# A change to a kernel

A Trainium2 kernel in raw Bass. Each change is traced through the code before it is run; then its result is given, and at the end why.

## The inputs

From the reference program:

~~~python
D_MODEL = 1024
BATCH = 1
SEQ = 256
DEPTH = 2
N_EVEN = (DEPTH + 1) // 2
N_ODD = DEPTH // 2
D_FF = 2816
N_MOD = 9
EPS = 1e-6
ATT_HEADS = 4
ATT_QK_DIM = 64
ATT_V_DIM = 2 * ATT_QK_DIM
QK_COLS = ATT_HEADS * 2 * ATT_QK_DIM
ATT_WIDTH = ATT_HEADS * ATT_V_DIM
Q_BLOCK = 128
POOL_WINDOWS = (2, 4, 8, 16)
POOL_GROUPS = len(POOL_WINDOWS)
POOL_WIDTH = D_MODEL // 2
POOL_GROUP_DIM = POOL_WIDTH // POOL_GROUPS
AB_IN_WIDTH = 2 * QK_COLS + ATT_WIDTH + POOL_WIDTH
MIX_WIDTH = ATT_WIDTH + POOL_WIDTH
CONV_WIDTH = D_MODEL
CONV_K = 3
DEPTH_2 = 1
ROPE_THETA = 500000.0
NORM_EPS = 1e-6
MLA_HEADS = 8
MLA_NOPE = 64
MLA_ROPE = 32
MLA_V = 64
KV_LORA = 4 * MLA_V
Q_LORA = 3 * KV_LORA
ATTN_Q_BLOCK = 128
MOBA_HEADS = 8
MOBA_HD = 64
MOBA_ROT = MOBA_HD // 4
MOBA_BLOCK = 256
MOBA_TOPK = 3
MOBA_Q_CHUNK = 32
N_GROUPS = 4
EXPERTS_PER_GROUP = 8
N_EXPERTS = N_GROUPS * EXPERTS_PER_GROUP
EXPERT_TOPK = 2
EXPERT_FF = 256
EXPERT_BLOCK = 256
IN_WIDTH = sum(IN_SPLITS)
def setup_inputs(seed=0):
    out = dict(first_inputs(seed))
    for name, value in second_inputs(seed + 1).items():
        if name != "x":
            out[name + "_2"] = value
    return out
def setup_inputs(seed=0):
    import zlib
    import numpy as np
    out = dict(_drawn_inputs(seed))
    spreads = {}
    factors = {'qk_norm_g': 3.026,
     'lambda_q1': 8.0,
     'attn_norm_2': 8.0,
     'q_norm_2': 8.0,
     'kv_norm_2': 8.0,
     'ffn_norm_2': 4.344,
     'b_router_group_2': 7.728,
     'b_router_expert_2': 8.0,
     'final_norm_2': 2.805}
    for name, (base, spread) in spreads.items():
        noise = np.random.default_rng([zlib.crc32(name.encode()), seed]).standard_normal(out[name].shape)
        drawn = base * np.exp(spread * noise) if base else spread * noise
        out[name] = jnp.asarray(drawn.astype(out[name].dtype))
    for name, factor in factors.items():
        out[name] = (out[name] * factor).astype(out[name].dtype)
    return out
~~~

## The kernel

This version passes the check below. Parts that the changes do not touch are left out, as marked.

~~~python
from contextlib import ExitStack
import numpy as np
import concourse.bass as bass
from concourse import mybir
F32 = mybir.dt.float32
F32R = mybir.dt.float32r
ALU = mybir.AluOpType
ACT = mybir.ActivationFunctionType
AX_X = mybir.AxisListType.X
P = 128
T = 256
D = 1024
KT = D // P
F = 2816
CH = 256
NCH = F // CH
NE = 32
NQ = NE // 4
SLOTS = 32
# ... lines 20 to 23 left out
NMOD = 9
# ... lines 25 to 28 left out
UW = 2048
TQ = T // 4
# ... lines 31 to 88 left out
        half = rot // 2
# ... lines 90 to 113 left out
ROWS = {}
# ... lines 115 to 117 left out
    ROWS[_name] = (_n, _k)
    _n += _k
NROWS = _n
def build(nc, a, const_dram, out):
    first, widths, chunk0 = slot_plan()
    const_np, const_at = constants()
    late_at = const_at["before"][0]
    ctx = ExitStack()
    with ctx:
# ... lines 127 to 133 left out
        def sem(name):
            if name not in sem_of:
                sem_of[name] = ctx.enter_context(nc.semaphore(name))
            return sem_of[name]
        raw = [sb(f"raw{s}", [P, UW]) for s in range(3)]
        whi = [sb(f"whi{s}", [P, UW], F32R) for s in range(3)]
        wlo = [sb(f"wlo{s}", [P, UW], F32R) for s in range(3)]
        ada_raw = sb("ada_raw", [P, 2, UW])
# ... lines 142 to 145 left out
        mhi = sb("mhi", [P, KT, T], F32R)
        mlo = sb("mlo", [P, KT, T], F32R)
# ... lines 148 to 158 left out
        cst = sb("cst", [P, late_at])
        zeros = sb("zeros", [P, P], F32R)
        vcols = sb("vcols", [P, NROWS])
        bada = sb("bada", [P, 2 * NMOD * KT])
        modv = sb("modv", [P, 2 * NMOD * KT])
        adarow = sb("adarow", [P, T])
        cact = sb("cact", [P, KT])
        gmod = sb("gmod", [P, KT])
        ghalf = sb("ghalf", [P, KT])
        lam = sb("lam", [P, 8])
# ... lines 169 to 177 left out
        spare = [sb(f"spare{i}", [P, UW]) for i in range(2)]
        def c_(name, rows=slice(0, P)):
            o, n = const_at[name]
            return cst[rows, o:o + n] if o < late_at else late[rows, o - late_at:o - late_at + n]
        def col(name, k=0, n=1):
            o, _ = ROWS[name]
            return vcols[:, o + k:o + k + n]
        def mod(layer, v, k=None):
            o = (layer * NMOD + v) * KT
            return modv[:, o:o + KT] if k is None else modv[:, o + k:o + k + 1]
# ... lines 188 to 207 left out
        vrows = ar(2048, P)
        brows = arena[0:72, 2048 + P:2048 + 3 * P].rearrange("p (l n) -> p l n", l=2)
# ... lines 210 to 221 left out
        def plain_over(under, column=0):
            return nc.alloc_sbuf_tensor_at(f"plain_{under}_{column}", [P, UW], F32, offset=offset_of[under] + 4 * column)[:, :]
# ... lines 224 to 232 left out
        GATE, UP, DOWN = 0, 1, 2
        split_area = {name: plain_over(name) for name in ("whi0", "wlo0", "whi1", "wlo1", "whi2", "wlo2")}
# ... lines 235 to 266 left out
        ps = ctx.enter_context(nc.psum_tensor("ps", [P, 8, 512], F32))
# ... lines 268 to 281 left out
        landed = [sem(f"landed{s}") for s in range(3)]
# ... lines 283 to 290 stand in the diff
        class Tally:
# ... lines 292 to 296 left out
        def query_rs(i):
            h, half = divmod(i, 2)
# ... lines 299 to 308 stand in the diff
            return w[:, bass.ds(c * n, n)].rearrange("(k p) n -> p k n", p=P)
        def unit_source(stage, u):
            if stage == "mix0":
                if u < 8:
                    return kxn(a["w_in_ab"][0], (0, 512, 1536, 1792, 256, 768, 1024, 1280)[u], 256)
# ... lines 314 to 329 left out
            if u < 24:
                return kxn(w, C_GA + (u - 16) * 256, 256)
            if u < 28:
                return kxn(a[("w_o_mla_2", "w_o_moba_2")[u % 2]][0], ((u - 24) // 2) * 512, 512)
            return kxn(a["w_out_2"][0], (u - 28) * 256, 256)
        @block.sync
# ... lines 336 to 363 stand in the diff
                    sp.wait_ge(ada_used[i], n)
                rows_ = a["w_ada"][layer][r * 256:(r + 1) * 256, :]
                src = rows_[:, bass.ds(v * D, D)] if not isinstance(v, int) else rows_[:, v * D:(v + 1) * D]
                sp.dma_start(ada_raw[:, i, :].rearrange("p (k n) -> p k n", k=2),
                             src.rearrange("(k p) n -> p k n", p=P)).then_inc(ada_landed[i], 16)
            last_down = []
            def load(s, n, src, width=UW):
                if s == 2 and last_down:
                    load_last = last_down.pop()
                    load_last()
                if not isinstance(n, int) or n > 0:
                    sp.wait_ge(split[s], n)
                k = src.shape[1]
                sp.dma_start(raw[s][:, 0:width].rearrange("p (k n) -> p k n", k=k), src).then_inc(landed[s], 16)
# ... lines 378 to 380 left out
            def chunk_loads(stage, wg, wu, wd, ada=None):
# ... lines 382 to 385 left out
                def down(c):
# ... lines 387 to 410 left out
                for c in range(2 * looped + 1, NCH - 1):
# ... lines 412 to 414 left out
                    down(c)
                last_down.append(lambda: down(NCH - 1))
            ADA_BEHIND = {1: (7, (0, 1)), 5: (7, (2, 3))}
# ... lines 418 to 428 stand in the diff
                small(wrout[:, :, NG + EG * g:NG + EG * g + EG],
                      a["w_router_expert_2"][0, g].rearrange("(k p) e -> p k e", p=P))
            small(brout[:, 0:NG], a["b_router_group_2"].to_broadcast([P, NG]))
            small(brout[:, NG:NG + NE], a["b_router_expert_2"].rearrange("l g e -> l (g e)").to_broadcast([P, NE]))
            small(gdeal[:, :], a["ffn_norm_2"][0].rearrange("(p k) -> p k", p=P))
            def dense(stage, layer, j, ada):
                wg, wu, wd = a["ffn_wg"][layer, j], a["ffn_wu"][layer, j], a["ffn_wd"][layer, j]
                def down(c):
# ... lines 437 to 450 left out
            def expert_load(q, kind, j, e=None, row=None):
                e = 4 * q + j if e is None else e
                w = (a["w_exp_gate_2"], a["w_exp_up_2"], a["w_exp_down_2"])[kind]
                w = w[0, e] if isinstance(e, int) else w[0, bass.ds(e, 1)].rearrange("e k n -> (e k) n")
                w = w.rearrange("(p k) n -> p k n", p=P)
# ... lines 456 to 462 stand in the diff
                    expert_load(0, GATE, u // 2 - 10)
            sp.wait_ge(sem("o_split"), 8)
# ... lines 465 to 467 left out
            sp.wait_ge(split[2], n_loads[2])
            expert_load(0, UP, 0)
            sp.wait_ge(sem("mixed"), 2)
# ... lines 471 to 474 left out
            sp.wait_ge(sem("mixed_split"), 2)
            expert_load(0, UP, 3)
            sp.wait_ge(split[0], n_loads[0])
            expert_load(0, DOWN, 0)
            sp.wait_ge(split[1], n_loads[1])
            expert_load(0, DOWN, 1)
            sp.wait_ge(used[2], n_loads[2])
            expert_load(0, DOWN, 2)
            expert_load(0, DOWN, 3)
            sp.wait_ge(used[0], n_loads[0])
            expert_load(1, GATE, 0)
            expert_load(1, GATE, 1)
# ... lines 487 to 501 stand in the diff
            sp.wait_ge(sem("overflow_known"), 1)
            has_spill = sp.value_load(overflow[0:1, 0:1], min_val=0, max_val=1)
            with sp.If(has_spill > 0):
                with sp.Fori(0, NE) as e:
                    for kind in (GATE, UP, DOWN):
                        sp.wait_ge(expert_used[kind], e + NQ)
                        expert_load(NQ, kind, 0, e)
            for t in range(2):
                for half in range(2):
                    sp.wait_ge(sem(("out_early", "out_late")[half]), t + 1)
                    sp.dma_start(out[0, t * P:(t + 1) * P, half * 512:(half + 1) * 512],
                                 token_half(xout, t, half)).then_inc(sem("out_stored"), 16)
            sp.wait_ge(sem("out_stored"), 64)
        @block.gpsimd
        def _(pool):
# ... lines 517 to 522 left out
            pool.memset(zeros[:, :].bitcast(F32), 0.0).then_inc(sem("zeros_ready"), 1)
# ... lines 524 to 528 left out
            src, dst = pool_in, pool_a
            for g, w in enumerate((2, 4, 8, 16)):
                h = w // 2
                link(pool.tensor_tensor(dst[:, g:4, 16:PADT], src[:, g:4, 16:PADT], src[:, g:4, 16 - h:PADT - h], ALU.add))
                o, _ = const_at["inv_count"]
# ... lines 534 to 540 left out
                if g == 0:
                    src, dst = pool_a, pool_b
                else:
                    src, dst = dst, src
        @block.tensor
        def _(pe):
# ... lines 547 to 559 left out
            turn = [0, 0, 0]
            def slot_ready(s):
                turn[s] += 1
                pe.wait_ge(split[s], turn[s])
            def feature_major(s, outs, nk, m, xh, xl, k0_=0, step=None, ready=None):
                cols = widths[s][turn[s] - 1] // nk
# ... lines 566 to 575 left out
            def both_parts(s, k, m):
                o = ps[:, m, :]
# ... lines 578 to 584 stand in the diff
                                 start, k == KT - 1, shared=True)
                for k in range(KT):
                    wait("h_ready")
                    for m in range(2):
                        mm = both_parts(0, k, m) if summed else product(0, k, m, k == 0 and m == 0)
# ... lines 590 to 595 stand in the diff
            def first_units(freed_by):
                slot_ready(0)
                own(0)
                first_two(second=lambda: (slot_ready(1), own(1)))
# ... lines 600 to 615 left out
            def token_major(stage, u, freed_by):
# ... lines 617 to 626 left out
                        pe.matmul(o, hhi[:, k, tt], wl[:, k, :], start=False, stop=False)
                        mm = pe.matmul(o, hlo[:, k, tt], wh[:, k, :], start=False, stop=(k == KT - 1))
# ... lines 629 to 635 stand in the diff
                                      xin[:, t, k * P:(k + 1) * P], ident)
                if k % 2:
                    mm.then_inc(sem("xT_ready"), 1)
            wait("rows_landed", 16 * 17)
# ... lines 640 to 644 left out
            pe.matmul(ps[:, 7, 400:402], ones, lam[:, 0:2], start=True, stop=True).then_inc(sem("lam_sum"), 1)
# ... lines 646 to 650 left out
            def zeros_into(o, n):
                for _ in range(n):
                    pe.matmul(o, zeros[:, :], zeros[:, :].rearrange("p (o n) -> p o n", o=1).to_broadcast([P, 2, P]),
                              start=True, stop=True, skip_group_check=True)
# ... lines 655 to 663 left out
            def norm_sums(vectors, fill):
# ... lines 665 to 677 left out
                pe.wait_ge(sem("mod_ready"), vectors)
                wait("norm_rs")
                for j in range(4):
                    mm = pe.matmul(ps[:, 6, T + j * TQ:T + (j + 1) * TQ], ident[:, 32 * j:32 * j + 1].to_broadcast([P, P]), rstd[:, 0:TQ],
                                   start=True, stop=True)
                mm.then_inc(sem("norm_spread"), 1)
                freed[6] = (sem("t_ready"), KT * norms[0])
# ... lines 685 to 691 stand in the diff
                for kk in range(2):
                    k = 2 * r + kk
                    for j in range(4):
                        mm = pe.matmul(ps[32 * j:32 * j + 32, 6, 0:T], cact[:, k:k + 1].to_broadcast([P, 32]),
                                       ada_raw[:, i, kk * D + j * T:kk * D + (j + 1) * T],
                                       start=(k == 0), stop=(k == KT - 1))
                mm.then_inc(ada_used[i], 1)
            def ada_turn(v):
# ... lines 700 to 702 left out
                mm.then_inc(sem("adacol_ready"), 1)
                if isinstance(v, int):
                    freed[6] = (sem("mod_ready"), v + 1)
            def ada_reduce(v, n):
                pe.wait_ge(ada_used[1], v * 2 + 2)
                pe.wait_ge(sem("mod_ready"), v)
                for j in range(4):
                    mm = pe.matmul(ps[32 * j:32 * j + 32, 6, 0:T], ones[:, 0:32], adasum[:, j * T:(j + 1) * T],
                                   start=True, stop=True)
                mm.then_inc(sem("ada_reduced"), 1)
# ... lines 713 to 728 stand in the diff
                def gate(c):
                    pe.wait_ge(split[0], c + b0[0] + 1)
                    pe.wait_ge(sem("gate_summed"), c + ch)
# ... lines 732 to 735 left out
                def up(c):
                    pe.wait_ge(split[1], c + b0[1] + 1)
                    if not (isinstance(c, int) and c + ch == 0):
                        pe.wait_ge(sem("hid_done"), c + ch)
# ... lines 740 to 748 left out
                def down(c, parity, last=False):
# ... lines 750 to 753 left out
                    pe.wait_ge(sem("hid_split"), c + ch + 1)
                    wh = whi[2][:, :].rearrange("p (k n) -> p k n", k=2)
                    wl = wlo[2][:, :].rearrange("p (k n) -> p k n", k=2)
                    for m in range(KT):
                        if last and m == 4:
                            pe.wait_ge(split[2], c + b0[2] + 1)
# ... lines 760 to 770 left out
                pe.wait_ge(split[0], b0[0] + 1)
                own(7)
# ... lines 773 to 782 stand in the diff
                        gate(c + 1)
                        up(c + 1)
# ... lines 785 to 797 left out
                        pair(i)
# ... lines 799 to 805 stand in the diff
                for i in sources:
# ... lines 807 to 849 left out
            def diff_scores(h):
                for half in range(2):
                    rows = slice(64 * half, 64 * half + 64)
# ... lines 853 to 973 left out
            def rope(r):
# ... lines 975 to 979 left out
                elif r < 5:
                    src = q0[:, 2 * (r - 1):2 * r, :] if r < 3 else k0[:, 2 * (r - 3):2 * (r - 2), :]
# ... lines 982 to 1143 left out
            def gather(r, columns_):
                for part in (htok_hi, htok_lo):
                    if r == 0:
                        wait("htok_high" if part is htok_hi else "htok_split", 4)
                    for i in range(4):
# ... lines 1149 to 1155 left out
                                mm = pe.matmul(ps[:, 2 + i, (k % 2) * T:(k % 2 + 1) * T], part[:, t, k * P:(k + 1) * P], pick[:, t, columns_],
                                               start=(part is htok_hi and t == 0 and k % 2 == 0), stop=(part is htok_lo and t == 1), skip_group_check=True)
# ... lines 1158 to 1165 stand in the diff
                for k in range(KT):
                    if q == 0 and kind == GATE and k % 2 == 0:
                        pe.wait_ge(sem(("gathered_act", "gathered_dve")[k // 2 % 2]), k // 4 + 1)
                    for j in range(4):
                        sl = slice(SLOTS * j, SLOTS * (j + 1))
                        mm = pe.matmul(ps[sl, kind, 0:CH], h[:, k, sl], expert_w(q, kind, j)[:, k * CH:(k + 1) * CH],
                                       start=(k == 0), stop=(k == KT - 1))
                mm.then_inc(expert_used[kind], 1)
# ... lines 1174 to 1178 left out
            def out_of_hidden(q):
                pe.wait_ge(sem("moe_hidT"), q + 1)
                if q:
                    pe.wait_ge(sem("y_split"), 2 * q)
                last = q == NQ - 1
# ... lines 1184 to 1194 stand in the diff
                                           start=(k == 0), stop=(k == 1), skip_group_check=True)
                        if (k, n) == (1, 0):
# ... lines 1197 to 1199 left out
                mm.then_inc(expert_used[DOWN], 1)
            def scatter(q):
                for pr in range(4):
# ... lines 1203 to 1208 left out
                    if q == NQ - 1:
                        mm.then_inc(sem("summed"), 1)
# ... lines 1211 to 1261 left out
            with pe.If(has_spill > 0):
                pe.wait_ge(sem("x_added"), 4)
                pe.wait_ge(sem("whole_pick"), 1)
                gather(4, slice(0, T))
                pe.wait_ge(sem("gathered_act"), 10)
                pe.wait_ge(sem("gathered_dve"), 10)
                for b in range(2, 6):
# ... lines 1269 to 1275 stand in the diff
                                mm = pe.matmul(ps[:, t, kind * CH:(kind + 1) * CH], h_slots[0][:, k, t * P:(t + 1) * P],
                                               expert_w(NQ, kind, 0)[:, k * CH:(k + 1) * CH], start=(k == 0), stop=(k == KT - 1))
                        mm.then_inc(expert_used[kind], 1)
                    pe.wait_ge(sem("moe_hidden"), e + (NQ + 1))
                    for t in range(2):
                        for k in range(2):
# ... lines 1282 to 1288 stand in the diff
                            mm = pe.matmul(ps[:, 2 + pr, :], hidT2[:, t, k, :], expert_w(NQ, DOWN, 0)[:, k * D + half * 512:k * D + (half + 1) * 512],
                                           start=False, stop=False, skip_group_check=True)
                    mm.then_inc(expert_used[DOWN], 1)
        @block.scalar
        def _(act):
            wait = Tally(act)
            turn = [0, 0, 0]
            def split_high(s, n, width=UW):
                act.wait_ge(landed[s], (n + 1) * 16)
                if not isinstance(n, int) or n > 0:
                    act.wait_ge(used[s], n)
                act.activation(whi[s][:, 0:width], raw[s][:, 0:width], ACT.Copy).then_inc(high[s], 1)
            def refill(s):
                n = turn[s]
                if n < len(widths[s]):
                    split_high(s, n, widths[s][n])
                    turn[s] += 1
            def copy(o, i, scale=1.0):
                return act.activation(o, i, ACT.Copy, scale=scale)
            def norm(slots=(), width=TQ):
                if stats[0]:
                    act.wait_ge(sem("table_in"), stats[0])
                stats[0] += 1
                act.activation(lam[:, 6:7], eps, ACT.Sqrt).then_inc(sem("table_in"), 1)
                for pr in range(4):
                    if pr < len(slots):
                        refill(slots[pr])
                    wait("x_ready")
                    act.activation(hf[:, 2 * pr:2 * pr + 2, :], xT[:, 2 * pr:2 * pr + 2, :], ACT.Square).then_inc(sem("sq_ready"), 1)
                roots(D, width)
            def roots(width, n, b=7, o=0):
                wait("stat_ready")
                act.activation(root[:, o:o + n], ps[:, b, 0:n], ACT.Sqrt, bias=eps[:, 0:1], scale=1.0 / width).then_inc(sem("stat_read"), 1)
            def norm_high(shift):
                for k in range(KT):
                    wait("t_ready")
                    if shift is None:
                        copy(hhi[:, k, :], hf[:, k, :]).then_inc(sem("h_high"), 1)
                    else:
# ... lines 1328 to 1341 stand in the diff
                def gate_low_part(c):
                    act.wait_ge(used[0], c + b0[0] + 1)
                    if not (isinstance(c, int) and c + ch == 0):
                        act.wait_ge(sem("hid_done"), c + ch)
                    copy(silu.rearrange("p (m t) -> p m t", m=2), ps[:, 0:2, T:2 * T]).then_inc(sem("gate_low"), 1)
                def gate(c):
                    act.wait_ge(sem("gate_summed"), c + ch + 1)
                    act.activation(silu[:, :], silu[:, :], ACT.Silu).then_inc(sem("silu_done"), 1)
                def high_hidden(c, parity):
                    act.wait_ge(sem("hid_done"), c + ch + 1)
                    if not (isinstance(c, int) and c < 2):
                        act.wait_ge(used[2], c + b0[2] - 1)
                    act.activation(hidhi[parity][:, :, :], hid[:, :].rearrange("p (k t) -> p k t", k=2), ACT.Copy).then_inc(sem("hid_high"), 1)
                def last_halves():
                    n = b0[2] + count - 1
                    act.wait_ge(landed[2], (n + 1) * 16)
                    act.wait_ge(sem("down_half"), ch + count - 1 - CHUNKED.index(stage))
                    act.activation(columns(whi[2], 0), columns(raw[2], 0), ACT.Copy).then_inc(sem("last_high"), 1)
# ... lines 1360 to 1480 left out
            def latent_high(j):
                wait("latent_normed")
                sl = slice(0, 6) if j == 0 else slice(6, 8)
# ... lines 1484 to 1560 left out
            for piece in range(3):
                wait("x_turned")
                for t in range(2):
                    src = ps[:, 4 + t, :] if piece == 0 else ps[:, 5 + piece, t * T:(t + 1) * T]
# ... lines 1565 to 1656 left out
        def _(dve):
            wait = Tally(dve)
            turn = [0, 0, 0]
# ... lines 1660 to 1668 left out
            def refill(s):
                n = turn[s]
                if n < len(widths[s]):
                    split_low(s, n, widths[s][n])
                    turn[s] += 1
# ... lines 1674 to 1676 left out
            dve.memset(vrows[:, :], 0.0).then_inc(sem("rows_cleared"), 1)
# ... lines 1678 to 1683 left out
            link(dve.tensor_scalar(col("subln"), col("subln"), 1.0 - LAM_INIT, None, ALU.mult))
            dve.tensor_scalar(col("lam", 0), col("lam", 0), 1.0, None, ALU.mult).then_inc(sem("vcols_done"), 1)
            dve.wait_ge(sem("vcols_done"), 1)
            link(dve.tensor_tensor(lam[:, 0:1], col("lam", 0), col("lam", 1), ALU.mult))
            dve.tensor_tensor(lam[:, 1:2], col("lam", 2), col("lam", 3), ALU.mult).then_inc(sem("lam_prod"), 1)
# ... lines 1689 to 1691 left out
            def ada_rows(v):
                dve.wait_ge(ada_used[1], v * 2 + 2)
                dve.tensor_copy(adarow[:, :], ps[:, 6, 0:T]).then_inc(sem("adarow_ready"), 1)
            def ada_sum_rows(n):
                dve.wait_ge(sem("ada_reduced"), n + 1)
                dve.tensor_copy(adarow[:, :], ps[:, 6, 0:T]).then_inc(sem("adarow_ready"), 1)
# ... lines 1698 to 1704 stand in the diff
                        if kk:
                            dve.wait_ge(sem("ada_step"), n * 4 + (r + 1))
                        elif r:
                            dve.wait_ge(ada_used[1 - i], v * 2 + ((r - 1) // 2 + 1))
# ... lines 1709 to 1712 left out
                        ins.then_inc(ada_used[i] if kk else sem("ada_step"), 1)
            def ada_mod(v):
                dve.wait_ge(sem("adacol_ready"), v + 1)
                src = ps[:, 6, T:2 * T].rearrange("p (b j r) -> p j b r", b=2, j=4)[:, :, :, 0]
                sl = bass.ds(v * KT, KT) if not isinstance(v, int) else slice(v * KT, (v + 1) * KT)
                dve.tensor_tensor(modv[:, sl].rearrange("p (j b) -> p j b", j=4), src,
                                  bada[:, sl].rearrange("p (j b) -> p j b", j=4), ALU.add).then_inc(sem("mod_ready"), 1)
# ... lines 1720 to 1733 stand in the diff
                    gain = gmod
                factor = rstd[:, 0:T]
                if not inverted:
                    wait("stat_read")
                    dve.reciprocal(rstd[:, 0:TQ], root[:, 0:TQ]).then_inc(sem("norm_rs"), 1)
                    if slot is not None:
                        refill(slot)
                    wait("norm_spread")
                    factor = ps[:, 6, T:2 * T]
                def scaled(k):
                    stt(hf[:, k, :], xT[:, k, :], gain[:, k:k + 1], factor, ALU.mult, ALU.mult).then_inc(sem("t_ready"), 1)
                def low(k):
                    wait("h_high")
                    if shift is None:
                        ins = dve.tensor_tensor(hlo[:, k, :], hf[:, k, :], hhi[:, k, :].bitcast(F32), ALU.subtract)
                    else:
                        ins = stt(hlo[:, k, :], hf[:, k, :], shift[:, k:k + 1], hhi[:, k, :].bitcast(F32), ALU.add, ALU.subtract)
# ... lines 1751 to 1763 stand in the diff
                def gate_sum(c):
                    dve.wait_ge(sem("gate_low"), c + ch + 1)
                    low = silu.rearrange("p (m t) -> p m t", m=2)
                    dve.tensor_tensor(low, ps[:, 0:2, 0:T], low, ALU.add).then_inc(sem("gate_summed"), 1)
                def hidden(c, parity):
                    dve.wait_ge(sem("silu_done"), c + ch + 1)
                    dve.wait_ge(used[1], c + b0[1] + 1)
                    dve.tensor_tensor(hid[:, :], silu[:, :], ps[:, 7, :], ALU.mult).then_inc(sem("hid_done"), 1)
                def hidden_low(c, parity):
                    dve.wait_ge(sem("hid_high"), c + ch + 1)
                    dve.tensor_tensor(hidlo[parity][:, :, :], hid[:, :].rearrange("p (k t) -> p k t", k=2),
                                      hidhi[parity][:, :, :].bitcast(F32), ALU.subtract).then_inc(sem("hid_split"), 1)
                def last_halves():
                    wait("last_high")
                    dve.tensor_tensor(columns(wlo[2], 0), columns(raw[2], 0), columns(whi[2], 0).bitcast(F32),
                                      ALU.subtract).then_inc(sem("last_split"), 1)
                    dve.wait_ge(high[2], b0[2] + count)
                    dve.tensor_tensor(columns(wlo[2], 1), columns(raw[2], 1), columns(whi[2], 1).bitcast(F32),
                                      ALU.subtract).then_inc(split[2], 1)
# ... lines 1783 to 1824 left out
            def add_output(stage, scale=None, half=False, vectors=0):
                if half:
                    dve.wait_ge(sem("mod_ready"), vectors)
                    link(dve.tensor_scalar(ghalf[:, :], scale, 0.5, None, ALU.mult))
                    scale = ghalf
                for k in range(KT):
                    src = ps[:, 2 + k // 2, (k % 2) * T:(k % 2 + 1) * T]
# ... lines 1832 to 1873 left out
                stt(dst, dst, col("subln"), ps[:, 7, :].rearrange("p (n t) -> p n t", n=2), ALU.mult, ALU.mult).then_inc(sem("o_normed"), 1)
# ... lines 1875 to 1984 left out
            def rope(r):
# ... lines 1986 to 1989 left out
                if r == 0:
                    rows = slice(64, 96)
# ... lines 1992 to 1997 left out
                if r < 5:
                    rows, c, s = slice(0, P), cos_b, sin_b
                    x = q0[:, 2 * (r - 1):2 * r, :] if r < 3 else k0[:, 2 * (r - 3):2 * (r - 2), :]
                else:
                    rows, c, s = slice(64, 96), cos_a, sin_a
# ... lines 2003 to 2008 left out
            def latent(j):
                wait("stat_read")
                sl = slice(j * T, (j + 1) * T)
# ... lines 2012 to 2016 left out
            def latent_low(j):
                wait("latent_high")
                sl = slice(0, 6) if j == 0 else slice(6, 8)
# ... lines 2020 to 2063 left out
            for j in range(2):
# ... lines 2065 to 2067 left out
                for which in range(2):
# ... lines 2069 to 2073 left out
                    src = ps[:, banks[which]:banks[which] + 2, :].rearrange("p b (n t) -> p (b n) t", n=2)
# ... lines 2075 to 2237 left out
def kernel(**inputs):
# ... lines 2239 to 2246 left out
    table, _ = constants()
    arrays["const_dram"] = table
    const_dram = nc.dram_tensor("const_dram", table.shape, F32, kind="ExternalInput").ap()
# ... lines 2250 to 2253 left out
~~~

## The check

Each version is built for the chip and then run in the instruction-level simulator with its race detector on. The run must end, and the outputs must be finite and agree with the reference within bounds. A version can fail by a data race, a semaphore race, a deadlock, NaN or inf, wrong values, a read of memory that it has not written, or a refusal by the build. The simulator fills memory that was never written with NaN and refuses most reads of bytes that still belong to an earlier tile.

## Change 1, to the kernel above

~~~diff
--- before.py
+++ after.py
@@ -283,8 +283,8 @@
         high = [sem(f"high{s}") for s in range(3)]
         split = [sem(f"split{s}") for s in range(3)]
         used = [sem(f"used{s}") for s in range(3)]
-        expert_landed = [[sem(f"{kind}_landed{j}") for j in range(4)] for kind in ("gate", "up", "down")]
-        last_row_landed = [sem(f"last_row_landed{j}") for j in range(4)]
+        expert_landed = [sem(f"{kind}_landed") for kind in ("gate", "up", "down")]
+        last_row_landed = sem("last_row_landed")
         expert_used = [sem(f"{kind}_used") for kind in ("gate", "up", "down")]
         ada_landed = [sem(f"ada_landed{i}") for i in range(2)]
         ada_used = [sem(f"ada_used{i}") for i in range(2)]
@@ -299,10 +299,15 @@
             o = 16 * (h // 2) + 4 * (h % 2) + half
             return col_rs[:, o:o + 3:2]
         weighed = {"ffn0": 0, "ffn1": 5, "ffn2": 10}
+        FIRST_VECTORS = (1, 0)
+        first_landed = [sem(f"first_landed{i}") for i in range(8)]
+        def first_place(n, r):
+            return (ada_raw[:, 0, :], ada_raw[:, 1, :], spare[0][:, :], spare[1][:, :],
+                    split_area["whi2"], split_area["wlo2"], plain_over("mhi"), plain_over("mlo"))[4 * n + r]
         n_loads = [len(w) for w in widths]
         block = ctx.enter_context(nc.Block())
-        def columns(t, half):
-            return t[:, :].rearrange("p (k n) -> p k n", k=2)[:, :, half * UW // 4:(half + 1) * UW // 4]
+        def columns(t, half, k=2):
+            return t[:, :].rearrange("p (k n) -> p k n", k=k)[:, :, half * UW // (2 * k):(half + 1) * UW // (2 * k)]
         def kxn(w, c0, n):
             return w[:, c0:c0 + n].rearrange("(k p) n -> p k n", p=P)
         def dyn(w, c, n=CH):
@@ -336,28 +341,8 @@
         def _(sp):
             def small(dst, src, name="small_landed"):
                 sp.dma_start(dst, src).then_inc(sem(name), 16)
+            small(cst[:, 0:2 * P], const_dram[:, 0:2 * P], "ident_landed")
             small(xin, a["x"][0].rearrange("(t p) d -> p t d", p=P), "x_landed")
-            small(cst[:, :], const_dram[:, 0:late_at], "const_landed")
-            sp.wait_ge(sem("rows_cleared"), 1)
-            def rows(name, src, cols=slice(0, P)):
-                o, n = ROWS[name]
-                small(vrows[o:o + n, cols], src, "rows_landed")
-            rows("c", a["c"].rearrange("a (k p) -> (a k) p", p=P))
-            rows("norm_g", a["norm_g"].rearrange("l n (k p) -> (l n k) p", p=P))
-            rows("conv_w", a["conv_w"].rearrange("l n (k p) -> (l n k) p", p=P))
-            rows("pool_scale", a["pool_scale"].rearrange("l (k p) -> (l k) p", p=P))
-            rows("attn_norm", a["attn_norm_2"].rearrange("l (k p) -> (l k) p", p=P))
-            rows("q_norm", a["q_norm_2"].rearrange("l (k p) -> (l k) p", p=P))
-            rows("kv_norm", a["kv_norm_2"].rearrange("l (k p) -> (l k) p", p=P))
-            rows("ffn_norm", a["ffn_norm_2"].rearrange("l (k p) -> (l k) p", p=P))
-            rows("final_norm", a["final_norm_2"].rearrange("(k p) -> k p", p=P))
-            rows("subln", a["subln_g"])
-            for half in range(2):
-                rows("qk_g", a["qk_norm_g"][0], slice(64 * half, 64 * half + 64))
-            o, _ = ROWS["lam"]
-            for i, name in enumerate(("lambda_q1", "lambda_k1", "lambda_q2", "lambda_k2")):
-                small(vrows[o + i:o + i + 1, 0:64], a[name], "rows_landed")
-            small(brows[:, :, :], a["b_ada"].rearrange("l (r p) -> r l p", p=P), "rows_landed")
             def ada_load(layer, v, r, n):
                 i = r % 2
                 if not isinstance(n, int) or n > 0:
@@ -418,11 +403,18 @@
             def vector_loads(v, quarters=(0, 1, 2, 3)):
                 for r in quarters:
                     ada_load(v // NMOD, v % NMOD, r, 2 * v + r // 2)
-            for v in range(2):
-                vector_loads(v, (0, 1))
-                load(v, 0, kxn((a["ffn_wg"], a["ffn_wu"])[v][0, 0], 0, CH))
-                vector_loads(v, (2, 3))
+            def first_load(n, r):
+                rows_ = a["w_ada"][0][r * 256:(r + 1) * 256, FIRST_VECTORS[n] * D:(FIRST_VECTORS[n] + 1) * D]
+                sp.dma_start(first_place(n, r).rearrange("p (k n) -> p k n", k=2),
+                             rows_.rearrange("(k p) n -> p k n", p=P)).then_inc(first_landed[4 * n + r], 16)
+            for n in range(2):
+                for r in range(4):
+                    first_load(n, r)
+                if n == 0:
+                    load(0, 0, kxn(a["ffn_wg"][0, 0], 0, CH))
+            load(1, 0, kxn(a["ffn_wu"][0, 0], 0, CH))
             load(2, 0, a["ffn_wd"][0, 0][0:CH, :].rearrange("(k p) n -> p k n", p=P))
+            small(cst[:, 2 * P:], const_dram[:, 2 * P:late_at], "const_landed")
             small(poolw[:, :, :], a["pool_w"][0].rearrange("g c d -> c g d"))
             small(wrout[:, :, 0:NG], a["w_router_group_2"][0].rearrange("(k p) g -> p k g", p=P))
             for g in range(NG):
@@ -456,7 +448,7 @@
                 o, k = expert_w(q, kind, j).rearrange("p (k n) -> p k n", k=w.shape[1]), slice(0, w.shape[1])
                 if row is not None:
                     k = slice(row, row + 1)
-                sp.dma_start(o[:, k, :], w[:, k, :]).then_inc(last_row_landed[j] if row else expert_landed[kind][j], 16)
+                sp.dma_start(o[:, k, :], w[:, k, :]).then_inc(last_row_landed if row else expert_landed[kind], 16)
             for u in range(31):
                 load_unit("blk2", u)
                 if u in (20, 22):
@@ -487,15 +479,15 @@
             sp.wait_ge(used[1], n_loads[1])
             expert_load(1, GATE, 2)
             expert_load(1, GATE, 3)
+            sp.wait_ge(expert_landed[UP], 64)
             for j in range(3):
-                sp.wait_ge(expert_landed[UP][j], 16)
                 expert_load(1, UP, j)
             for m in range(ring_index(NQ, GATE, 0)):
                 q, rest = divmod(m + RING_AT, 12)
                 kind, j = divmod(rest, 4)
                 user, uses = ring_user(m)
                 sp.wait_ge(expert_used[user], uses)
-                sp.wait_ge(expert_landed[kind][j], 16 * q)
+                sp.wait_ge(expert_landed[kind], 64 * q)
                 expert_load(q, kind, j, row=0 if (q, kind) == (NQ - 1, DOWN) else None)
             for j in range(4):
                 expert_load(NQ - 1, DOWN, j, row=1)
@@ -578,7 +570,7 @@
                 c = slice(k * 2 * P + m * P, k * 2 * P + (m + 1) * P)
                 pe.matmul(o, whi[s][:, c], h_both[:, k, :, :], start=(k == 0), stop=False, skip_group_check=True)
                 return pe.matmul(o[:, 0:T], wlo[s][:, c], hhi[:, k, :], start=False, stop=(k == KT - 1), skip_group_check=True)
-            def first_two(second, summed=False):
+            def first_two(second, summed=False, second_half=None):
                 def product(s, k, m, start):
                     c = slice(k * 2 * P + m * P, k * 2 * P + (m + 1) * P)
                     return three(ps[:, 7 if summed else s, m * T:(m + 1) * T], whi[s][:, c], wlo[s][:, c], hhi[:, k, :], hlo[:, k, :],
@@ -590,6 +582,8 @@
                 mm.then_inc(used[0], 1)
                 second()
                 for m in range(2):
+                    if m and second_half:
+                        second_half()
                     for k in range(KT):
                         mm = product(1, k, m, k == 0)
                 mm.then_inc(used[1], 1)
@@ -629,7 +623,7 @@
                 mm.then_inc(used[s], 1)
                 frees(b, freed_by)
             wait("x_landed", 16)
-            wait("const_landed", 16)
+            wait("ident_landed", 16)
             for k in range(KT):
                 for t in range(2):
                     mm = pe.transpose(ps[:, 2 + k // 2, (k % 2) * T + t * P:(k % 2) * T + (t + 1) * P],
@@ -685,7 +679,7 @@
                 keep_clock(fill)
             def ada_quarter(r, n, v_before=None):
                 i = r % 2
-                pe.wait_ge(ada_landed[i], (n + 1) * 16)
+                pe.wait_ge(ada_landed[i], (n + 1) * 16 - 64)
                 if r == 0:
                     if not isinstance(v_before, int) or v_before > 0:
                         pe.wait_ge(sem("mod_ready"), v_before)
@@ -713,16 +707,29 @@
             def ada_half(v, half):
                 for r in (2 * half, 2 * half + 1):
                     ada_quarter(r, 2 * v + half, v)
-            def ada_vector(v):
-                ada_half(v, 0)
-                ada_half(v, 1)
+            def first_quarter(n, r):
+                pe.wait_ge(first_landed[4 * n + r], 16)
+                if n and r == 0:
+                    pe.wait_ge(sem("mod_ready"), 1)
+                w = first_place(n, r)
+                for kk in range(2):
+                    k = 2 * r + kk
+                    for j in range(4):
+                        mm = pe.matmul(ps[32 * j:32 * j + 32, 6, 0:T], cact[:, k:k + 1].to_broadcast([P, 32]),
+                                       w[:, kk * D + j * T:kk * D + (j + 1) * T], start=(k == 0), stop=(k == KT - 1))
+                mm.then_inc(ada_used[r % 2], 1)
             wait("cact_ready")
-            ada_half(0, 0)
+            first_quarter(0, 0)
             pe.wait_ge(sem("lam_exp"), 1)
             first_norm_sums()
-            ada_half(0, 1)
+            for r in range(1, 4):
+                first_quarter(0, r)
             ada_turn(0)
-            ada_vector(1)
+            wait("zeros_ready")
+            for r in range(4):
+                zeros_into(ps[:, 5, T:2 * T], 6)
+                first_quarter(1, r)
+            zeros_into(ps[:, 5, T:2 * T], 6)
             ada_turn(1)
             def chunked(stage, layer_v=None, nv=5):
                 b0, ch, count = first[stage], chunk0[stage], NCH
@@ -773,10 +780,12 @@
                 if ch:
                     pe.wait_ge(sem("gate_summed"), ch)
                 def second():
-                    pe.wait_ge(split[1], b0[1] + 1)
                     if ch:
+                        pe.wait_ge(split[1], b0[1] + 1)
                         pe.wait_ge(sem("hid_done"), ch)
-                first_two(second, summed=True)
+                    else:
+                        wait("first_up_split")
+                first_two(second, summed=True, second_half=None if ch else lambda: pe.wait_ge(split[1], 1))
                 def pair(i, v=None):
                     for half in range(2):
                         c = i * 2 + half
@@ -799,7 +808,6 @@
                 down(count - 1, (count - 1) % 2, last=True)
                 for s in range(3):
                     turn[s] = b0[s] + count
-            wait("zeros_ready")
             chunked("ffn0", 2)
             def column_sums(select, sources, n):
                 own(7)
@@ -1158,8 +1166,7 @@
                         if part is htok_lo:
                             mm.then_inc(sem("gathered"), 1)
             def into_hidden(q, kind):
-                for j in range(4):
-                    pe.wait_ge(expert_landed[kind][j], 16 * (q + 1))
+                pe.wait_ge(expert_landed[kind], 64 * (q + 1))
                 if q:
                     pe.wait_ge(sem("moe_silu") if kind == GATE else sem("moe_hidT"), q)
                 h = h_slots[q // 2][:, :, (q % 2) * P:(q % 2 + 1) * P]
@@ -1184,11 +1191,10 @@
                 for first, second in (((0, 0), (0, 1)), ((1, 0), (1, 1))) if last else (((0, 0), (1, 0)), ((0, 1), (1, 1))):
                     for k, n in (first, second):
                         if (k, n) == (0, 0) or last and n == 0:
-                            for j in range(4):
-                                if k:
-                                    pe.wait_ge(last_row_landed[j], 16)
-                                else:
-                                    pe.wait_ge(expert_landed[DOWN][j], 16 * (q + 1))
+                            if k:
+                                pe.wait_ge(last_row_landed, 64)
+                            else:
+                                pe.wait_ge(expert_landed[DOWN], 64 * (q + 1))
                         for j in range(4):
                             sl = slice(SLOTS * j, SLOTS * (j + 1))
                             mm = pe.matmul(ps[sl, 6 + n, :], hidT[:, k, sl], expert_w(q, DOWN, j)[:, k * D + n * 512:k * D + (n + 1) * 512],
@@ -1269,7 +1275,7 @@
                     open_bank(b)
                 with pe.Fori(0, NE) as e:
                     for kind in (GATE, UP):
-                        pe.wait_ge(expert_landed[kind][0], e * 16 + 16 * (NQ + 1))
+                        pe.wait_ge(expert_landed[kind], e * 16 + (64 * NQ + 16))
                         pe.wait_ge(sem("moe_hidden"), e + NQ)
                         for t in range(2):
                             for k in range(KT):
@@ -1282,7 +1288,7 @@
                             mm = pe.transpose(ps[:, 6, t * T + k * P:t * T + (k + 1) * P], dealt(hid2[:, t, :], k, 2), ident)
                     mm.then_inc(sem("moe_turned"), 1)
                     pe.wait_ge(sem("moe_hidT"), e + (NQ + 1))
-                    pe.wait_ge(expert_landed[DOWN][0], e * 16 + 16 * (NQ + 1))
+                    pe.wait_ge(expert_landed[DOWN], e * 16 + (64 * NQ + 16))
                     for pr in range(4):
                         half, t = divmod(pr, 2)
                         for k in range(2):
@@ -1328,14 +1334,38 @@
                         act.activation(hhi[:, k, :], hf[:, k, :], ACT.Identity, bias=shift[:, k:k + 1]).then_inc(sem("h_high"), 1)
             eps = lam[:, 7:8]
             stats = [0]
+            act.wait_ge(sem("rows_cleared"), 1)
+            def rows(name, src, cols=slice(0, P)):
+                o, n = ROWS[name]
+                act.dma_start(vrows[o:o + n, cols], src).then_inc(sem("rows_landed"), 16)
+            rows("c", a["c"].rearrange("a (k p) -> (a k) p", p=P))
+            rows("norm_g", a["norm_g"].rearrange("l n (k p) -> (l n k) p", p=P))
+            rows("conv_w", a["conv_w"].rearrange("l n (k p) -> (l n k) p", p=P))
+            rows("pool_scale", a["pool_scale"].rearrange("l (k p) -> (l k) p", p=P))
+            rows("attn_norm", a["attn_norm_2"].rearrange("l (k p) -> (l k) p", p=P))
+            rows("q_norm", a["q_norm_2"].rearrange("l (k p) -> (l k) p", p=P))
+            rows("kv_norm", a["kv_norm_2"].rearrange("l (k p) -> (l k) p", p=P))
+            rows("ffn_norm", a["ffn_norm_2"].rearrange("l (k p) -> (l k) p", p=P))
+            rows("final_norm", a["final_norm_2"].rearrange("(k p) -> k p", p=P))
+            rows("subln", a["subln_g"])
+            for half in range(2):
+                rows("qk_g", a["qk_norm_g"][0], slice(64 * half, 64 * half + 64))
+            o, _ = ROWS["lam"]
+            for i, name in enumerate(("lambda_q1", "lambda_k1", "lambda_q2", "lambda_k2")):
+                act.dma_start(vrows[o + i:o + i + 1, 0:64], a[name]).then_inc(sem("rows_landed"), 16)
+            act.dma_start(brows[:, :, :], a["b_ada"].rearrange("l (r p) -> r l p", p=P)).then_inc(sem("rows_landed"), 16)
             wait("vcols_done")
             act.activation(cact[:, :], col("c", 0, KT), ACT.Silu).then_inc(sem("cact_ready"), 1)
             wait("lam_sum")
             act.activation(lam[:, 2:4], ps[:, 7, 400:402], ACT.Exp).then_inc(sem("lam_exp"), 1)
             norm(width=T)
             refill(0)
-            refill(1)
+            act.wait_ge(sem("mod_ready"), 2)
             norm_high(mod(0, 0))
+            act.wait_ge(landed[1], 16)
+            act.activation(columns(whi[1], 0, KT), columns(raw[1], 0, KT), ACT.Copy).then_inc(sem("first_up_high"), 1)
+            act.activation(columns(whi[1], 1, KT), columns(raw[1], 1, KT), ACT.Copy).then_inc(high[1], 1)
+            turn[1] += 1
             refill(2)
             def chunked(stage):
                 b0, ch, count = first[stage], chunk0[stage], NCH
@@ -1698,7 +1728,7 @@
             def ada_weigh(v, n, quarters):
                 for r in quarters:
                     i = r % 2
-                    dve.wait_ge(ada_landed[i], v * 32 + (16 * (r // 2) + 16))
+                    dve.wait_ge(ada_landed[i], v * 32 + (16 * (r // 2) - 48))
                     for kk in range(2):
                         k = 2 * r + kk
                         w, weight = ada_raw[:, i, kk * D:(kk + 1) * D], cact[:, k:k + 1]
@@ -1720,14 +1750,18 @@
             def root_inverse():
                 wait("stat_read")
                 link(dve.reciprocal(rstd[:, 0:T], root[:, 0:T]))
+            def first_vector(n):
+                ada_rows(n)
+                v = FIRST_VECTORS[n]
+                dve.wait_ge(sem("adacol_ready"), n + 1)
+                src = ps[:, 6, T:2 * T].rearrange("p (b j r) -> p j b r", b=2, j=4)[:, :, :, 0]
+                sl = slice(v * KT, (v + 1) * KT)
+                dve.tensor_tensor(modv[:, sl].rearrange("p (j b) -> p j b", j=4), src,
+                                  bada[:, sl].rearrange("p (j b) -> p j b", j=4), ALU.add).then_inc(sem("mod_ready"), 1)
             root_inverse()
             refill(0)
-            ada_rows(0)
-            ada_mod(0)
-            refill(1)
-            ada_rows(1)
-            ada_mod(1)
-            def norm(gain, shift, scale=None, final=False, vectors=0, inverted=False, slot=None):
+            first_vector(0)
+            def norm(gain, shift, scale=None, final=False, vectors=0, inverted=False, slot=None, after=None):
                 if scale is not None:
                     dve.wait_ge(sem("mod_ready"), vectors)
                     link(stt(gmod[:, :], scale, 1.0, gain, ALU.add, ALU.mult))
@@ -1751,13 +1785,27 @@
                     ins.then_inc(sem("h_ready"), 1)
                 for k in range(KT):
                     scaled(k)
-                    if k and not final:
+                    if k and not final and not after:
                         low(k - 1)
+                if after:
+                    after()
+                    for k in range(KT - 1):
+                        low(k)
                 if not final:
                     low(KT - 1)
             def ng(l, i):
                 return col("norm_g", (l * 3 + i) * KT, KT)
-            norm(ng(0, 0), mod(0, 0), mod(0, 1), vectors=2, inverted=True)
+            def first_shift():
+                first_vector(1)
+                dve.wait_ge(sem("mod_ready"), 2)
+            norm(ng(0, 0), mod(0, 0), mod(0, 1), vectors=1, inverted=True, after=first_shift)
+            wait("first_up_high")
+            dve.tensor_tensor(columns(wlo[1], 0, KT), columns(raw[1], 0, KT), columns(whi[1], 0, KT).bitcast(F32),
+                              ALU.subtract).then_inc(sem("first_up_split"), 1)
+            dve.wait_ge(high[1], 1)
+            dve.tensor_tensor(columns(wlo[1], 1, KT), columns(raw[1], 1, KT), columns(whi[1], 1, KT).bitcast(F32),
+                              ALU.subtract).then_inc(split[1], 1)
+            turn[1] += 1
             refill(2)
             def chunked(stage, vec=None, nv=5):
                 b0, ch, count = first[stage], chunk0[stage], NCH
~~~

### Trace

1. The diff, hunk by hunk.
 - `expert_landed` and `last_row_landed` go from one semaphore per kind and j to one per kind.
 - `first_landed[0..7]`, `first_place` and `columns(t, half, k)` are new.
 - SP: the first 256 columns of `cst` load alone on `ident_landed`, the 17 row loads leave, `first_load` replaces eight `ada_load` calls, and the rest of `cst` comes later on `const_landed`.
 - SP and PE: landed counts become 64 per q.
 - PE: `first_two` takes `second_half`. `const_landed` becomes `ident_landed`. `ada_landed` counts drop by 64. `first_quarter` and `zeros_into` on bank 5 arrive, and `zeros_ready` is awaited earlier.
 - ACT: issues the row loads, waits `mod_ready` 2, and splits `raw[1]` in two halves.
 - DVE: `ada_weigh` counts change, `first_vector` and `after=first_shift` are new, and the low half of unit 1 is split in two.

2. Row loads. ACT may start HWDGE copies. Ten single loads, two for `qk_g`, four for lambda and one for `brows` make 17, and PE waits `16 * 17`. ACT first waits `rows_cleared` 1, which DVE's `memset(vrows)` raises, so the WAW on `vrows` stays ordered. ACT's `vcols_done` wait comes after the issues, so no cycle forms.

3. Ada counts. `first_quarter` raises `ada_used[r % 2]`: r=0,2 raise index 0 and r=1,3 index 1, twice per vector, 4 each in all. The next `ada_load` has v=2, n=4 and waits `ada_used[i]` 4, so `ada_raw` is free then. `ada_landed` now starts at 0. For n=4 PE's formula gives 5*16-64 = 16; for n=5, 32. DVE, v=2: 64+0-48 = 16 for r=0,1 and 32 for r=2,3. A middle one, v=7, r=2: DVE's formula gives 224+16-48 = 192, against PE's n=15: 256-64 = 192. They agree.

4. Places of the first loads. Each of the eight has its own semaphore, so out-of-order DMA completion does no harm. `first_place(0, 0..3)` is `ada_raw` 0,1 and `spare` 0,1; `(1, 0..3)` is the bytes of `whi2`, `wlo2`, `mhi`, `mlo`. Each is 2048 fp32, and `mhi` is 8*256 elements, so the size fits.
 Can ACT's `refill(2)` overwrite `whi2` while PE still reads it? ACT has waited `mod_ready` 2. That follows `adacol_ready` 2, raised by a PE instruction after all eight quarters; the Trainium skill's TensorE page says matmuls complete in program order. DVE's write of `wlo2` follows its own `mod_ready` 2. Later users of `mhi` and `spare` stand in left-out lines.

5. `plain_over("mhi")` runs on every call of `first_place`, sixteen times with one name, `plain_mhi_0`. Whether the builder objects to a repeated name is not stated, and nothing printed shows it. It stays a risk.

6. Order of vectors. `FIRST_VECTORS = (1, 0)`: n=0 loads the scale, into `modv` columns 8:16, raising `mod_ready` to 1. `norm(..., vectors=1)` reads `mod(0, 1)`, the same columns. The shift lands as `mod_ready` 2; ACT waits 2 before `norm_high`, and DVE waits 2 in `first_shift` before any `low`. `scaled(0..7)` raises `t_ready` eight times, then `low(0..6)` and `low(7)` each wait `h_high`. Is there a cycle? DVE in `first_vector(1)` needs only PE, PE needs only `mod_ready` 1 and DMAs, and ACT then runs. None.

7. Bank 6. PE's second vector overwrites columns 0:T only after `if n and r == 0: pe.wait_ge(sem("mod_ready"), 1)`, when DVE has finished both reads of the bank. The 32-row outputs keep the previous shape and start flags.

8. Bank 5. `zeros_into(ps[:, 5, T:2 * T], 6)` uses `start=True` where x's transposes for k=7 were. ACT waits four `x_ready` before its last square, and its root comes from `ps[:, 7, 0:n]` after the sums, so the sums in `first_norm_sums` depend on copies already taken. PE's `ada_turn(0)` also follows DVE's adarow copy, hence earlier DVE work. No reader of bank 5 remains; `chunked` later writes it on PE itself. `zeros` is guarded by the moved `wait("zeros_ready")`.

9. Unit 1 in halves. With k=8, `columns(whi[1], 0, KT)` takes columns 0:128 of each 256, and `product(1, k, m)` uses `k*256 + m*128`: half 0 is exactly m=0. ACT raises `first_up_high`, then `high[1]` to 1. DVE raises `first_up_split`, waits `high[1]` 1, then raises `split[1]` to 1. PE waits `first_up_split` before m=0 and `split[1]` 1 before m=1. SP's next load of `raw[1]` waits `split[1]` 1, after both reads. Both `turn[1]` advance once; `split_high` for n=0 had no `used` wait to lose. With `ch` nonzero the old waits remain.

10. Expert counts. Four loads of 16 make 64 per q. `load(1, UP, 0)` now waits UP 64, so q=1 increments cannot stand in for q=0. The ring starts after 4 GATE and 3 UP of q=1, so m=0 would be UP j=3 with wait 64; each later load of round q waits 64*q, all earlier rounds landed. DOWN for q=3: row 0 counts on `expert_landed[DOWN]` (`row` 0 is false), row 1 on `last_row_landed`, 64. Spill: 256+16 for e=0, 16 more per e, one load at a time behind `expert_used`.

11. GATE of q=1 is the odd one. No printed line makes SP wait GATE 64 before `expert_load(1, GATE, 0)`, while PE waits 64 for q=0. The Trainium skill's DMA page warns that two DMAs in flight on one semaphore can fill each other's count, and completion is not FIFO. Could GATE of q=1 stand in for a late GATE of q=0? SP passes `mixed`, `mixed_split` and `used[0]` waits, none of which follows from GATE's landing by a printed line. Per j, the old version had the same pair, 16 against 32, with no printed wait either; merging widens it to eight increments. Lines 465 to 467 and 471 to 474 are left out, so this is a real doubt, not a demonstrated fault.

12. `const_landed`. PE's wait is removed; `ident_landed` covers columns 0:256, where ident and ones must lie, though the layout is left out. Readers of the later columns, such as Pool's `inv_count`, must be ordered after that load; lines 517 to 522, 524 to 528 and 1678 to 1683 are left out. No printed line decides it.

13. Weighing: every count that can be run closes. The three open items, in order of being met, are the repeated allocation name, later constants, and the GATE pair; none is shown to fail. The riskiest new access that closes is `whi2` reused as a load area, closed by ACT's `act.wait_ge(sem("mod_ready"), 2)`. A pass is forecast, with a semaphore or data race as the main alternative.

Verdict before the run: it passes the check (chance of passing: 64 in 100).

### Result

The version read memory that it had not written, or went out of bounds.

~~~text
RuntimeError: Attempt to read data for sbuf tensor plain_mhi_0_1164 (id: 100) accessed memory that's potentially conflicting with
  - plain_mhi_0_92 (line 223, 
~~~

## Trying a fix

Step 5 named it: each `first_place` call allocates again, so `plain_mhi_0_1164`, the tensor read, conflicts with `plain_mhi_0_92` on the same bytes. The message is cut after line 223. The repair must give load and matmul the same tensors, `plain_over("mlo")` included.

~~~diff
--- before.py
+++ after.py
@@ -302,7 +302,8 @@
         FIRST_VECTORS = (1, 0)
         first_landed = [sem(f"first_landed{i}") for i in range(8)]
+        first_areas = (ada_raw[:, 0, :], ada_raw[:, 1, :], spare[0][:, :], spare[1][:, :],
+                       split_area["whi2"], split_area["wlo2"], plain_over("mhi"), plain_over("mlo"))
         def first_place(n, r):
-            return (ada_raw[:, 0, :], ada_raw[:, 1, :], spare[0][:, :], spare[1][:, :],
-                    split_area["whi2"], split_area["wlo2"], plain_over("mhi"), plain_over("mlo"))[4 * n + r]
+            return first_areas[4 * n + r]
         n_loads = [len(w) for w in widths]
         block = ctx.enter_context(nc.Block())
~~~

With `first_areas` built once, SP writes and PE reads the same `mhi` and `mlo` views, as already holds for the `split_area` entries. Addresses, counts and waits stay the same, and no space is added. What the first fault may have hidden is a late reader of `cst` not ordered after its load, or the shared GATE count of step 11; both rest on left-out lines. A pass is likelier than not. Chance of passing: 73 in 100.

The patched version passed the check.

The run confirms that one pair of tensors satisfies the check; the patched version was not run on a chip. The patch leaves addresses, instructions and waits as they were, so it only quiets the check, and no wait was missing. It gives up nothing of the change and adds no order. Adding `"mhi"` and `"mlo"` to the names from which `split_area` is built, and reading them from there, would be another place; that was not run.

## Why change 1 failed

The check's statement gives the rule: most reads of bytes that still belong to an earlier tile are refused; here the address was equal. Before the change these loads went through `ada_raw`, allocated once for SP and PE.

Only the checker objects: both handles have offset `offset_of[under]`, and PE waits `first_landed[4 * n + r]` at 16, the count at which the Trainium skill's DMA page says all data has landed.

The trace in hindsight. Step 5 went wrong in its question. It counted the sixteen calls correctly, but asked only whether a repeated name is refused. The message shows distinct suffixes, so the name was no obstacle. The question not asked was which tensor SP writes and which PE reads.

Step 4 treated the bytes of `mhi` as one buffer: it checked the landing semaphores and the size, followed later overwriting only for `whi2` and `wlo2`, and did not ask which tensor owns the bytes. The `nc.alloc_sbuf_tensor_at` in `plain_over`, the once-built `split_area` and the stated refusal of an earlier tile's bytes showed the difference. Step 13 then chose `whi2` as riskiest, an entry with a shared handle, and forecast a pass.

Step 10 also has wrong numbers, without effect on the result. `NQ = NE // 4` is 8, so the split DOWN load is that of q=7, not q=3, and the spill wait `64 * NQ + 16` is 512+16 for e=0, not 256+16; the counts still close. Step 6 says that PE needs only `mod_ready` 1 and DMAs for the second vector, but PE also passes `wait("zeros_ready")`, which Pool's memset of `zeros` raises; the patched version shows no deadlock from it.

The GATE doubt of step 11 and the late-constants doubt of step 12 are untouched by the patched version. It passed the check, but this does not settle the GATE doubt for a chip.

To carry over. When a change puts an allocating call inside a helper used by both the loader and the reader, check that both get the same tensor object: equal offsets do not satisfy a checker that tracks which tensor owns the bytes.
